# A change to a kernel

A Trainium2 kernel in raw Bass. Each change is traced through the code before it is run; then its result is given, and at the end why.

## The inputs

From the reference program:

~~~python
D_MODEL = 1024
BATCH = 1
SEQ = 256
DEPTH = 2
CTX_LEN = 256
GRID_W = 64
EPS = 1e-6
BR_WIDTH = D_MODEL // 2
N_BRANCH = 3
DA_SUB = 64
DA_VDIM = 2 * DA_SUB
DA_HEADS = BR_WIDTH // DA_VDIM
DA_QK = DA_HEADS * 2 * DA_SUB
BLOCK_Q = 128
ROPE_BASE = 10000.0
ROPE_NF = DA_SUB // 4
HY_WIDTH = BR_WIDTH
HY_SHORT = 3
HY_BANDS = 16
HY_EMB = 1 + 2 * HY_BANDS
HY_HIDDEN = 64
HY_TARGET = 1e-2
HY_FAST_DECAY = 0.3
HY_SLOW_DECAY = 1.5
HY_MIN_DECAY = math.log(HY_TARGET) / HY_SLOW_DECAY
HY_MAX_DECAY = math.log(HY_TARGET) / HY_FAST_DECAY
GM_WIDTH = BR_WIDTH
GM_GROUPS = 8
GM_CHUNK = 128
COL_K = 0
COL_V = COL_K + DA_QK
COL_Q = COL_V + BR_WIDTH
COL_GA = COL_Q + DA_QK
COL_HY = COL_GA + BR_WIDTH
COL_GB = COL_HY + 3 * HY_WIDTH
COL_GM = COL_GB + BR_WIDTH
COL_GC = COL_GM + 2 * GM_WIDTH
COL_MG = COL_GC + BR_WIDTH
COL_END = COL_MG + N_BRANCH * D_MODEL
DEPTH_2 = 1
HEAD_DIM = 64
ROPE_DIM = HEAD_DIM // 4
ROPE_THETA = 500000.0
NORM_EPS = 1e-6
ATTN_SCALE = HEAD_DIM ** -0.5
def setup_inputs(seed=0):
    out = dict(first_inputs(seed))
    for name, value in second_inputs(seed + 1).items():
        if name != "x":
            out[name + "_2"] = value
    return out
def setup_inputs(seed=0):
    import zlib
    import numpy as np
    out = dict(_drawn_inputs(seed))
    spreads = {}
    factors = {'ada_b': 2.77,
     'da_lambda': 6.628,
     'da_subln': 5.5,
     'hy_short_b': 3.892,
     'gm_ln_g': 8.0,
     'gm_ln_b': 8.0,
     'gm_bs': 3.044,
     'nsa_q_gain_2': 6.534,
     'nsa_kc_gain_2': 8.0,
     'nsa_ks_gain_2': 8.0,
     'nsa_kw_gain_2': 8.0,
     'nsa_pe_k_2': 8.0,
     'nsa_pe_v_2': 3.997,
     'moba_q_gain_2': 6.482,
     'moba_k_gain_2': 7.4,
     'g_ple_2': 3.849}
    for name, (base, spread) in spreads.items():
        noise = np.random.default_rng([zlib.crc32(name.encode()), seed]).standard_normal(out[name].shape)
        drawn = base * np.exp(spread * noise) if base else spread * noise
        out[name] = __import__('jax').numpy.asarray(drawn.astype(out[name].dtype))
    for name, factor in factors.items():
        out[name] = (out[name] * factor).astype(out[name].dtype)
    return out
~~~

## The kernel

This version passes the check below. Parts that the changes do not touch are left out, as marked.

~~~python
import math
from contextlib import ExitStack, contextmanager
import numpy as np
import concourse.bass as bass
from concourse import mybir
F32 = mybir.dt.float32
F32R = mybir.dt.float32r
I32 = mybir.dt.int32
ACT = mybir.ActivationFunctionType
ALU = mybir.AluOpType
AXX = mybir.AxisListType.X
P = 128
D = 1024
KT = D // P
TOK = 256
ALL = 2 * TOK
BR = 512
BT = BR // P
HEADS = 4
DEPTH = 2
EPS = 1e-6
RAW = 4
SPLIT = 4
AHEAD = 2
D_FF = 2816
FT = D_FF // P
NCMP = 15
NEG = -1e30
TWO_PI = 2.0 * math.pi
MAGIC = 1.5 * 2.0 ** 23
LAYER_TILES = 24 + 4 + 4 + 4 + 12 + 4 + 4 + 12 + 36 + 8
TILES = DEPTH * LAYER_TILES + 8 + 8 + 4 + 4 + 4 + 4 + 24 + 8 + 2 * FT + FT + 8 + 2
def pi_parts():
    parts, rest = [], TWO_PI
    for _ in range(3):
        scale = 2.0 ** (8 - math.ceil(math.log2(rest)))
        part = math.floor(rest * scale) / scale
        parts.append(part)
        rest -= part
    return parts + [float(np.float32(rest))]
class Count:
    def __init__(self, sem):
        self.sem, self.off, self.sym = sem, 0, None
    def value(self, k=0):
        v = self.off + k
        return v if self.sym is None else self.sym + v
class Line:
    def __init__(self, eng, sem):
        self.eng, self.count = eng, Count(sem)
    def mark(self, ins):
        ins.then_inc(self.count.sem, 1)
        self.count.off += 1
        return (self.count, self.count.value())
    def wait(self, *marks):
        for m in marks:
            if m is not None:
                self.eng.wait_ge(m[0].sem, m[1])
    def last(self):
        return (self.count, self.count.value())
    def settle(self):
        self.eng.wait_ge(self.count.sem, self.count.value())
class SquareSum:
    def __init__(self, p, n, tiles=KT):
        self.p, self.n, self.tiles, self.k = p, n, tiles, 0
        self.late, self.read = None, [None, None]
    def add(self, src, *waits, mark=None):
        p, k = self.p, self.k
        p.act.wait(self.read[k % 2], *waits)
        a = (mark or p.act.mark)(p.nc.scalar.activation(p.tmp[:, k % 2, 0:self.n], src, ACT.Square))
        self.flush()
        self.late = (k, a)
        self.k += 1
    def flush(self):
        if self.late:
            p, (k, a) = self.p, self.late
            p.pe.wait(a)
            self.read[k % 2] = p.pe.mark(p.nc.tensor.matmul(p.M[0][:, 0:self.n], p.mean_all, p.tmp[:, k % 2, 0:self.n], start=(k == 0), stop=(k == self.tiles - 1)))
            self.late = None
    def finish(self):
        self.flush()
        p = self.p
        return p.rsqrt(p.tmp[:, 2, 0:self.n], p.M[0][:, 0:self.n], self.read[(self.tiles - 1) % 2])
class Program:
    def __init__(self, nc, ctx, ins, out):
# ... lines 85 to 88 left out
        self.hi = Count(self.sem("tile_hi"))
        self.lo = Count(self.sem("tile_lo"))
# ... lines 91 to 97 left out
        self.ready = None
        self.G = [ctx.enter_context(nc.psum_tensor(f"gemm_bank{i}", [P, 512], F32)) for i in range(4)]
        self.M = [ctx.enter_context(nc.psum_tensor(f"misc_bank{i}", [P, 512], F32)) for i in range(4)]
# ... lines 101 to 105 left out
        self.hhi = sb("hhi", [P, KT, ALL], F32R)
        self.hlo = sb("hlo", [P, KT, ALL], F32R)
# ... lines 108 to 113 left out
        self.tmp = sb("tmp", [P, 5, ALL])
# ... lines 115 to 118 left out
    def sem(self, name):
        return self.ctx.enter_context(self.nc.semaphore(name))
    def sb(self, name, shape, dt=F32):
        return self.ctx.enter_context(self.nc.sbuf_tensor(name, shape, dt))
    def load(self, name, dst=None, src=None, dt=F32, eng=None):
        src = self.ins[name] if src is None else src
        if dst is None:
            dst = self.sb(name + "_sb", list(src.shape), dt)[:]
        s = self.sem("in_" + name)
        (eng or self.nc.scalar).dma_start(dst, src).then_inc(s, 16)
        self.loads[name] = (dst, s)
        return dst
    def need(self, line, *names):
        for n in names:
            line.eng.wait_ge(self.loads[n][1], 16)
# ... lines 134 to 152 left out
    def plus(self, v):
        return v if self.sym_tile is None else self.sym_tile + v
    def fill(self, n=1):
        while n and self.fillers:
            self.fillers.pop(0)()
            n -= 1
    def stream(self):
        sp, w, s_lo = self.nc.sync, self.ins["stream"], self.lo.sem
        for r in range(RAW):
            sp.dma_start(self.raw[:, r, :], w[r]).then_inc(self.arrived[r], 16)
        turns, rest = divmod(TILES - RAW, RAW)
        with sp.Fori(0, turns, 1) as i:
            for r in range(RAW):
                sp.wait_ge(s_lo, i * RAW + (r + 1))
                sp.dma_start(self.raw[:, r, :], w[i * RAW + (RAW + r)]).then_inc(self.arrived[r], 16)
        for r in range(rest):
            sp.wait_ge(s_lo, turns * RAW + r + 1)
            sp.dma_start(self.raw[:, r, :], w[turns * RAW + RAW + r]).then_inc(self.arrived[r], 16)
    def split(self):
# ... lines 172 to 176 left out
        turn = self.plus(t - r) if self.sym_tile is not None else t - r
        act.wait_ge(self.arrived[r], turn * (16 // RAW) + 16)
        if t >= SPLIT:
            act.wait_ge(self.used.sem, self.plus(t - SPLIT + 1))
        act.activation(self.whi[:, s, :], self.raw[:, r, :], ACT.Copy).then_inc(self.hi.sem, 1)
        dve.wait_ge(self.hi.sem, self.plus(t + 1))
        dve.tensor_tensor(self.wlo[:, s, :], self.raw[:, r, :], self.whi[:, s, :].bitcast(F32), ALU.subtract).then_inc(self.lo.sem, 1)
    def tile(self, products):
        self.split()
        t = self.used.off
        self.nc.tensor.wait_ge(self.lo.sem, self.plus(t + 1))
        s = t % SPLIT
        last = products(self.whi[:, s, :], self.wlo[:, s, :])
        last.then_inc(self.used.sem, 1)
        self.used.off += 1
        return (self.used, self.used.value())
    def bank(self):
        e = self.free.off
        if e >= 4:
            self.nc.tensor.wait_ge(self.free.sem, self.free.value(-3))
        return self.G[e % 4]
    def release(self, ins):
        ins.then_inc(self.free.sem, 1)
        self.free.off += 1
        return (self.free, self.free.value())
    def three(self, out, w_hi, w_lo, r_hi, r_lo, first, last):
        mm = self.nc.tensor.matmul
        mm(out, w_lo, r_hi, start=first, stop=False)
        mm(out, w_hi, r_lo, start=False, stop=False)
        return mm(out, w_hi, r_hi, start=False, stop=last)
    def feature_tile(self, n, rhs=None, col=0, nk=KT, bank=None):
        r_hi, r_lo = rhs or (self.hhi, self.hlo)
        def products(hi, lo):
            for k in range(nk):
                if self.ready:
                    self.pe.wait(self.ready[k])
                c = slice(col + k * P, col + (k + 1) * P)
                m = self.three(bank[:, 0:n], hi[:, c], lo[:, c], r_hi[:, k, 0:n], r_lo[:, k, 0:n], k == 0, k == nk - 1)
            self.ready = None
            return m
        return products
    def token_gemm(self, ntt, evacuate, width=512):
        banks = []
        def one(g):
            def run():
                if g == 0:
                    for j in range(ntt):
                        self.nc.tensor.wait_ge(self.free.sem, self.free.value(j - 3))
                        banks.append(self.G[(self.free.off + j) % 4])
                def products(hi, lo):
                    for kk in range(2):
                        k = 2 * g + kk
                        c = slice(kk * 512, kk * 512 + width)
                        for j in range(ntt):
                            tk = slice(j * P, (j + 1) * P)
                            m = self.three(banks[j][:, 0:width], self.hhi[:, k, tk], self.hlo[:, k, tk], hi[:, c], lo[:, c], k == 0, k == KT - 1)
                    return m
                u = self.tile(products)
                if g == 3:
                    self.act.wait(u)
                    for j in range(ntt):
                        self.release(evacuate(j, banks[j]))
            return run
        return [one(g) for g in range(4)]
    def feature_gemm(self, tiles, n, evacuate):
        def one(j):
            def run():
                b = self.bank()
                u = self.tile(self.feature_tile(n, bank=b))
                self.release(evacuate(j, b, u))
            return run
        return [one(j) for j in range(tiles)]
    def halves(self, hi, lo, src, scale=1.0, waits=()):
        self.act.wait(*waits)
        a = self.act.mark(self.nc.scalar.activation(hi, src, ACT.Copy, scale=scale))
        self.dve.wait(a)
        return self.dve.mark(self.nc.vector.scalar_tensor_tensor(lo, src, scale, hi.bitcast(F32), ALU.mult, ALU.subtract))
    def rsqrt(self, dst, src, mark, bias=None):
        p = dst.shape[0]
        self.act.wait(mark)
        a = self.act.mark(self.nc.scalar.activation(dst, src, ACT.Sqrt, bias=(self.eps if bias is None else bias)[0:p, :]))
        self.dve.wait(a)
        return self.dve.mark(self.nc.vector.reciprocal(dst, dst))
    def sine(self, dst, arg, tmp, mark, p, big=False, shift=0.0):
# ... lines 261 to 264 left out
        def go(ins):
            dve.mark(ins)
            dve.settle()
# ... lines 268 to 317 left out
    def modulation_gemm(self, l, rows):
        nc, act, pe, dve = self.nc, self.act, self.pe, self.dve
        banks = []
        def one(c, k):
            def run():
                if k == 0:
                    if c == 0:
                        pe.wait(self.cond_mark)
                    banks.clear()
                    for j in range(2):
                        if self.free.off + j >= 4:
                            nc.tensor.wait_ge(self.free.sem, self.free.value(j - 3))
                        banks.append(self.G[(self.free.off + j) % 4])
                def products(hi, lo):
                    for j in range(2):
                        m = self.three(banks[j][0:2, :], self.chi[:, k, :], self.clo[:, k, :], hi[:, j * 512:(j + 1) * 512], lo[:, j * 512:(j + 1) * 512], k == 0, k == KT - 1)
                    return m
                u = self.tile(products)
                if k == KT - 1:
                    act.wait(u)
                    if c:
                        act.wait(self.turned)
                    for j in range(2):
                        done = self.release(nc.scalar.activation(rows[:, j, :], banks[j][0:2, :], ACT.Copy))
                    b = self.bank()
                    pe.wait(done)
                    for m in range(8):
                        t = nc.tensor.transpose(b[:, 2 * m:2 * m + 2], rows[:, m // 4, (m % 4) * P:(m % 4 + 1) * P], self.ident[0:2, 0:2])
                    self.turned = pe.mark(t)
                    dve.wait(self.turned)
                    self.release(nc.vector.tensor_copy(self.mods[l][:, 8 * c:8 * c + 8, :], b[:, 0:16].rearrange("p (m s) -> p m s", s=2)))
# ... lines 349 to 356 left out
        def bc(name, n):
            return self.loads[name][0].unsqueeze(2).broadcast_to([P, n, 2])
# ... lines 359 to 363 left out
    def make_h(self, n, scaled, shift, r_mark):
# ... lines 365 to 369 left out
        marks, ready = [None] * KT, []
        for k in range(KT + 1):
            if k < KT:
                t = self.tmp[:, slots[k % 4], 0:n]
                if k >= 4:
                    dve.wait(ready[k - 4])
                scaled(k, t)
                marks[k] = dve.last()
# ... lines 378 to 396 left out
        self.ready = ready
        return ready[-1]
    def pre_norm(self, mod_mark, sums):
        v = self.nc.vector
        m = sums.finish()
        self.act.wait(mod_mark)
        def scaled(k, t):
            for s in range(2):
                c = slice(s * TOK, (s + 1) * TOK)
                self.dve.mark(v.scalar_tensor_tensor(t[:, c], self.x[:, k, c], self.A[:, k, s:s + 1], self.tmp[:, 2, c], ALU.mult, ALU.mult))
        return self.make_h(ALL, scaled, lambda k, s: self.mod[:, k, s:s + 1], m)
    def lam(self, l):
# ... lines 409 to 424 left out
        return e[:, 3:4]
    def rope(self, ap, n, cos, sin, perm, mark, bank, tmp):
        nc, v, dve = self.nc, self.nc.vector, self.dve
        self.pe.wait(mark)
        p = self.pe.mark(nc.tensor.matmul(bank[:, 0:n], perm, ap, start=True, stop=True))
        dve.wait(p)
        dve.mark(v.tensor_tensor(tmp[:, 0:n], bank[:, 0:n], sin, ALU.mult))
        dve.mark(v.tensor_tensor(ap, ap, cos, ALU.mult))
        dve.settle()
        return dve.mark(v.tensor_tensor(ap, ap, tmp[:, 0:n], ALU.add))
    def diff_attention(self, l, parts, Kt, Qt, V, neg_lam, marks):
        nc, v, dve, act, pe = self.nc, self.nc.vector, self.dve, self.act, self.pe
        st = self.stat
        S = (self.M[0], self.M[1])
# ... lines 439 to 443 left out
        def scores(u):
            (q_off, k_off, nkeys), h, i = units[u]
            q = slice(q_off + i * P, q_off + (i + 1) * P)
            pe.wait(exp_done[0])
            for m in range(2):
                r = slice(m * 64, (m + 1) * 64)
                p = pe.mark(nc.tensor.matmul(S[m][:, 0:nkeys], Qt[r, h, q], Kt[r, h, k_off:k_off + nkeys], start=True, stop=True))
            return p
        def softmax(u, s_mark):
            nkeys = units[u][0][2]
            c = 10 * (u % 2)
            dve.wait(s_mark)
            for m in range(2):
                dve.mark(v.tensor_reduce(st[:, c + m:c + m + 1], S[m][:, 0:nkeys], AXX, ALU.max, negate=True))
            dve.settle()
            act.wait(dve.mark(v.tensor_scalar(st[:, c + 2:c + 4], st[:, c:c + 2], 0.125, None, ALU.mult)))
            for m in range(2):
                exp_done[0] = act.mark(nc.scalar.activation(self.tmp[:, m, 0:nkeys], S[m][:, 0:nkeys], ACT.Exp, bias=st[:, c + 2 + m:c + 3 + m], scale=0.125, accum_out=st[:, c + 4 + m:c + 5 + m]))
        def weights(u):
            nkeys = units[u][0][2]
            c = 10 * (u % 2)
            dve.wait(exp_done[0])
            dve.mark(v.reciprocal(st[:, c + 6:c + 8], st[:, c + 4:c + 6]))
            dve.settle()
            dve.mark(v.tensor_tensor(st[:, c + 7:c + 8], st[:, c + 7:c + 8], neg_lam, ALU.mult))
            dve.mark(v.tensor_scalar(self.tmp[:, 0, 0:nkeys], self.tmp[:, 0, 0:nkeys], st[:, c + 6:c + 7], None, ALU.mult))
            dve.settle()
            dve.wait(w_read[0])
            return dve.mark(v.scalar_tensor_tensor(self.tmp[:, 2, 0:nkeys], self.tmp[:, 1, 0:nkeys], st[:, c + 7:c + 8], self.tmp[:, 0, 0:nkeys], ALU.mult, ALU.add))
        def turn(u, w_mark):
            nkt = units[u][0][2] // P
            pe.wait(w_mark, *wt_copied[-1:])
            for kt in range(nkt):
                p = nc.tensor.transpose(self.M[2][:, kt * P:(kt + 1) * P], self.tmp[:, 2, kt * P:(kt + 1) * P], self.ident)
            w_read[0] = pe.mark(p)
            act.wait(w_read[0], pv_done[0])
            i = units[u][2]
            wt_copied.append(act.mark(nc.scalar.activation(
                self.wt[:, 0:nkt, i * P:(i + 1) * P], self.M[2][:, 0:nkt * P].rearrange("p (k q) -> p k q", k=nkt), ACT.Copy)))
        def values(u):
            (q_off, k_off, nkeys), h, i = units[u]
            if i == 0:
                return
            nkt = nkeys // P
            pe.wait(wt_copied[-1], out_done[0])
            for kt in range(nkt):
                p = nc.tensor.matmul(self.M[3][:, 0:TOK], V[:, k_off // P + kt, h * P:(h + 1) * P], self.wt[:, kt, :], start=(kt == 0), stop=(kt == nkt - 1))
            pv_done[0] = pe.mark(p)
            act.wait(pv_done[0])
            out_done[0] = act.mark(nc.scalar.activation(self.y[:, h, q_off:q_off + TOK], self.M[3][:, 0:TOK], ACT.Copy))
# ... lines 494 to 661 left out
    def gmlp(self, l, ntt, marks):
# ... lines 663 to 684 left out
        freed = [None] * 4
        tm_read = [None] * 4
        for t in range(ntt):
            for j in range(BT):
                b = self.M[j]
                pe.wait(freed[j])
                p = pe.mark(nc.tensor.matmul(b[:, 0:2 * P], vt[:, t, j * P:(j + 1) * P], ws[:, 2 * j:2 * j + 2, :], start=True, stop=True))
                dve.wait(p)
# ... lines 693 to 701 left out
    def merge(self, branches, n, gated):
# ... lines 703 to 705 left out
        with self.roll(branches, tile=12, bank=8, act=8, dve=8) as i:
            rhs = gated(i)
            for pair in range(4):
                def terms(hi, lo):
                    for o in range(2):
                        nc.tensor.wait_ge(self.free.sem, self.free.value(o - 3))
                        b = self.G[(self.free.off + o) % 4]
                        for k in range(BT):
                            c = slice((o * BT + k) * P, (o * BT + k + 1) * P)
                            m = self.three(b[:, 0:n], hi[:, c], lo[:, c], rhs[0](k), rhs[1](k), k == 0, k == BT - 1)
                    return m
                self.tile(terms)
                for o in range(2):
                    e = self.free.off % 4
                    sel = self.M[e]
                    u = self.tile(self.feature_tile(n, bank=sel))
# ... lines 722 to 734 left out
    def evacuate(m, b, u):
        act.wait(u)
        o = p.arena[:, m, 0:n]
        a = act.mark(nc.scalar.activation(o, b[:, 0:n], ACT.Identity, bias=sw[:, m, 3:4], scale=sw[:, m, 1:2]))
        dve.wait(a)
        o3 = o.rearrange("p (s t) -> p s t", s=seqs)
        b3 = b[:, 0:n].rearrange("p (s t) -> p s t", s=seqs)
        dve.mark(v.scalar_tensor_tensor(o3[:, :, 1:TOK], b3[:, :, 0:TOK - 1], sw[:, m, 0:1], o3[:, :, 1:TOK], ALU.mult, ALU.add))
        dve.settle()
        return v.scalar_tensor_tensor(o3[:, :, 0:TOK - 1], b3[:, :, 1:TOK], sw[:, m, 2:3], o3[:, :, 0:TOK - 1], ALU.mult, ALU.add)
    return evacuate
def gate_tile(p, n, slot, yt, j):
    nc, v, dve, act = p.nc, p.nc.vector, p.dve, p.act
    b = p.bank()
    u = p.tile(p.feature_tile(n, bank=b))
# ... lines 750 to 758 left out
    hi, lo = p.arena_r[:, slot, 0:n], p.arena_r[:, slot + 4, 0:n]
# ... lines 760 to 762 left out
def rotary_tables(p, mark):
# ... lines 764 to 769 left out
    for slot, shift in ((6, math.pi / 2), (7, 0.0)):
# ... lines 771 to 775 left out
        m = p.sine(dst, arg, k, dve.last(), P, big=True, shift=shift)
        p.fill()
        dve.wait(m)
        out.append(dst)
    return out[0], out[1], m
def block1_layer(p, l, x_mark, sums):
    nc, v, dve, act, pe = p.nc, p.nc.vector, p.dve, p.act, p.pe
    last = l == DEPTH - 1
    n = TOK if last else ALL
    mod_mark = p.modulation(l)
    neg_lam = p.lam(l)
    h_mark = p.pre_norm(mod_mark, sums)
    K, Q, V = p.arena[:, 12:16, :], p.arena[:, 16:20, :], p.arena[:, 20:24, :]
    def copy_to(dst, width):
        def evacuate(j, b, u):
            act.wait(u)
            return nc.scalar.activation(dst[:, j, 0:width], b[:, 0:width], ACT.Copy)
        return evacuate
    p.fillers += p.feature_gemm(4, ALL, copy_to(K, ALL)) + p.feature_gemm(4, n, copy_to(Q, n))
    p.fillers += p.token_gemm(4, lambda j, b: nc.scalar.activation(V[:, j, :], b[:, :], ACT.Copy))
    nc.gpsimd.wait_ge(x_mark[0].sem, x_mark[1])
    p.fill()
    filter_marks = p.hyena_filter(l)
    if last:
        p.trig = rotary_tables(p, h_mark)
    p.fill(12)
    kqv = (p.free, p.free.value())
    p.need(dve, "rope")
    p.need(pe, "rope", "perm1", "ident")
    dve.wait(kqv)
    pe.wait(kqv, *filter_marks)
# ... lines 807 to 809 left out
    p.fillers += p.feature_gemm(12, n, short_conv(p, l, n))
    rope = p.loads["rope"][0]
    bank_read = [None] * 4
    for j in range(8):
        T = (K, Q)[j // 4]
        pe.wait(bank_read[j % 4])
        if j == 4:
            p.fill()
        m = bank_read[j % 4] = p.rope(T[:, j % 4, 0:TOK], TOK, rope[:, 0, :], rope[:, 1, :], p.loads["perm1"][0], kqv, p.M[j % 4], p.tmp[:, j % 2, :])
    parts = [(0, 0, ALL)] if last else [(0, 0, ALL), (TOK, TOK, TOK)]
    a = p.diff_attention(l, parts, K, Q, V, neg_lam, (m,))
    p.fill(12)
    hy_mark = (p.free, p.free.value())
    gu, vt = p.arena[:, 16:20, :], p.arena[:, 20:24, :]
    ntt = n // P
    def gelu_to(j, b, u):
        act.wait(u)
        return nc.scalar.activation(gu[:, j, 0:n], b[:, 0:n], ACT.Gelu)
# ... lines 828 to 834 left out
    p.load(f"gm_bs{l}", p.arena[:, 12, :].rearrange("p (j q) -> p j q", q=P), eng=nc.gpsimd)
    p.fill(8)
    gm = (p.free, p.free.value())
    act.wait(b_mark)
# ... lines 839 to 842 left out
    c_mark = p.gmlp(l, ntt, (gm, b_mark))
    p.fill(4 + 24)
    for line in (pe, act, dve):
        line.wait(c_mark)
# ... lines 847 to 851 left out
    def gated(i):
        return (lambda k: arenaR[:, i * 8 + k, 0:n]), (lambda k: arenaR[:, i * 8 + (4 + k), 0:n])
    return gated, n
def block1_out(p, n, m_mark):
# ... lines 856 to 858 left out
    pe.wait(m_mark)
    p.ready = [p.halves(p.hhi[:, k, 0:n], p.hlo[:, k, 0:n], p.y[:, k, 0:n], 0.5) for k in range(KT)]
    sums = SquareSum(p, n)
    for o in range(KT):
        b = p.bank()
        u = p.tile(p.feature_tile(n, bank=b))
# ... lines 865 to 880 left out
def second_norm(p, gain, sums):
    v = p.nc.vector
    p.need(p.dve, gain)
    g = p.loads[gain][0]
    m = sums.finish()
    return p.make_h(TOK, lambda k, t: p.dve.mark(v.scalar_tensor_tensor(t, p.x[:, k, 0:TOK], g[:, k:k + 1], p.tmp[:, 2, 0:TOK], ALU.mult, ALU.mult)), None, m)
class Compress:
    def __init__(self, p, z, which, X, xh, xl):
        self.p, self.z, self.which, self.X, self.xh, self.xl = p, z, which, X, xh, xl
    def prepare(self, *waits):
# ... lines 891 to 900 left out
        for g in range(2):
            for half in range(2):
                jj = slice(8 * half, 8 * half + 8)
                blocks = pair[:, g, 8 * half:8 * half + 8 * NCMP].rearrange("p (n b) -> p b n", b=8)
                dve.mark(v.tensor_tensor(self.X[:, jj, g * NCMP:(g + 1) * NCMP], blocks, pe_t[:, jj].unsqueeze(2).broadcast_to([P, 8, NCMP]), ALU.add))
        dve.settle()
        self.ready = p.halves(self.xh[:], self.xl[:], self.X, 1.0, (dve.last(),))
    def products(self):
        p = self.p
        b = p.bank()
        p.pe.wait(self.ready)
        for g in range(4):
            def products(hi, lo):
                for q in range(4):
                    jj, c = 4 * g + q, slice(q * 256, (q + 1) * 256)
                    r = p.three(b[0:2 * NCMP, 0:256], self.xh[:, jj, :], self.xl[:, jj, :], hi[:, c], lo[:, c], jj == 0, jj == 15)
                return r
            u = p.tile(products)
# ... lines 919 to 925 left out
        self.silu = p.dve.mark(p.nc.vector.scalar_tensor_tensor(self.rows, self.rows, 1.0, linear, ALU.add, ALU.mult))
    def turn(self, hid):
        p = self.p
        b = p.bank()
        p.pe.wait(self.silu)
        for o in range(2):
            t = p.nc.tensor.transpose(b[:, o * 2 * NCMP:(o + 1) * 2 * NCMP], self.rows[:, o * P:(o + 1) * P], p.ident[0:2 * NCMP, 0:2 * NCMP])
        self.turned = p.pe.mark(t)
        p.act.wait(self.turned)
        return p.release(p.nc.scalar.activation(hid, b[:, 0:4 * NCMP].rearrange("p (o n) -> p o n", o=2), ACT.Copy, scale=0.5))
class HeadTiles:
    SLOTS = [0, 1, 2, 3, 6, 7] + list(range(8, 16))
    def __init__(self, p, Z, cos, sin):
        self.p, self.Z, self.cos, self.sin = p, Z, cos, sin
        self.late, self.n, self.read = None, 0, [None, None]
        self.sq = p.tmp[:, 0, :].rearrange("p (b t) -> p b t", b=2)
        self.rot = p.tmp[:, 1, :].rearrange("p (b t) -> p b t", b=2)
        self.done = {}
    def tile(self):
        p, n = self.p, self.n
        act, L = p.nc.scalar, p.loads
        b = p.bank()
        u = p.tile(p.feature_tile(TOK, bank=b))
        z = self.Z[:, self.SLOTS[n], :]
        p.act.wait(u, self.read[n % 2])
        a = p.act.mark(act.activation(z, b[:, 0:TOK], ACT.Identity, bias=p.zero, scale=L["head_gain"][0][:, n:n + 1]))
        r = p.release(act.activation(self.sq[:, n % 2, :], b[:, 0:TOK], ACT.Square))
        self.flush()
        self.late = (n, z, a, r)
        self.n += 1
    def flush(self):
        if not self.late:
            return
        p, (n, z, a, r) = self.p, self.late
        nc, v, L = p.nc, p.nc.vector, p.loads
        self.late = None
        turned = p.M[2 + n % 2]
        p.pe.wait(a, r, self.done.get(n - 2))
        self.read[n % 2] = p.pe.mark(nc.tensor.matmul(p.M[0][0:32, 0:TOK], L["head_sum"][0][:, n, :], self.sq[:, n % 2, :], start=(n == 0), stop=(n == 13)))
        q = p.pe.mark(nc.tensor.matmul(turned[:, 0:TOK], L["perm2"][0], z, start=True, stop=True))
        p.dve.wait(q)
        p.dve.mark(v.tensor_tensor(self.rot[:, n % 2, :], turned[:, 0:TOK], self.sin, ALU.mult))
        p.dve.mark(v.tensor_tensor(z, z, self.cos, ALU.mult))
        p.dve.settle()
        self.done[n] = p.dve.mark(v.tensor_tensor(z, z, self.rot[:, n % 2, :], ALU.add))
    def spread(self, hr):
        p = self.p
        for m, n in enumerate((4, 5, 10, 11, 12, 13)):
            z = self.Z[:, self.SLOTS[n], :]
            s = p.M[2 + m % 2]
            p.pe.wait(self.done[n - 2] if m < 2 else self.done[("k", m - 2)])
            q = p.pe.mark(p.nc.tensor.matmul(s[:, 0:TOK], p.loads["head_spread"][0][:, n, :], hr, start=True, stop=True))
            p.dve.wait(q)
            p.dve.settle()
            self.done[("k", m)] = p.dve.mark(p.nc.vector.tensor_tensor(z, z, s[:, 0:TOK], ALU.mult))
            p.fill()
class Attention:
    def __init__(self, p, Z, kcT, vc, VM, VS, factor, gates, cmp_add, YN, YM, ident_r, tri_r):
        self.p, self.Z, self.kcT, self.vc, self.VM, self.VS = p, Z, kcT, vc, VM, VS
        self.factor, self.gates, self.cmp_add, self.YN, self.YM = factor, gates, cmp_add, YN, YM
        self.ident_r, self.tri_r = ident_r, tri_r
        self.steps = [(i, j, ab) for i in range(2) for j in range(4) for ab in range(2)]
        a = p.arena
        self.E = [a[:, 12 + ab, :].rearrange("p (b t) -> p b t", t=TOK) for ab in range(2)]
        self.E2 = a[:, 14, :].rearrange("p (b t) -> p b t", t=TOK)
        self.PT = [a[:, 15 + ab, :].rearrange("p (b k q) -> p b k q", b=2, k=2) for ab in range(2)]
        self.PT2 = a[:, 17, :].rearrange("p (b k q) -> p b k q", b=2, k=2)
        self.PTc = p.y[0:NCMP, 11, 0:2 * P].rearrange("p (b q) -> p b q", b=2)
        self.Ec = p.y[:, 11, 2 * P:2 * P + 32].rearrange("p (b n) -> p b n", b=2)
        self.diag = [p.x[:, 0:3, TOK + ab * P:TOK + ab * P + P] for ab in range(2)]
        self.stat = [p.stat[:, 12 * ab:12 * ab + 12] for ab in range(2)]
        self.scored, self.exped, self.scaled, self.turned, self.copied, self.out, self.freed = ({} for _ in range(7))
    def scores(self, s):
        i, j, ab = self.steps[s]
        p, mm = self.p, self.p.nc.tensor.matmul
        A, B = p.M[2 * ab], p.M[2 * ab + 1]
        nk = P * (i + 1)
        r, q_, own = slice(ab * 64, ab * 64 + 64), slice(i * P, (i + 1) * P), slice(i * P, nk)
        p.pe.wait(self.freed.get(s - 2))
        for kind, (qt, kt) in enumerate(((j, 6), (j, 7), (8 + j, 12 + j))):
            bank, c = (A, kind * nk) if kind < 2 else (B, 0)
            mm(bank[:, c:c + nk], self.Z[r, qt, q_], self.Z[r, kt, 0:nk], start=True, stop=False)
            mm(bank[:, c + i * P:c + nk], self.ident_r, self.tri_r, start=False, stop=True)
        mm(B[:, TOK:TOK + NCMP], self.Z[r, j, q_], self.kcT[r, 0, 0:NCMP], start=True, stop=False)
        self.scored[s] = p.pe.mark(mm(B[:, TOK:TOK + NCMP], p.ident, self.cmp_add[:, i, :], start=False, stop=True))
    def maxima(self, s):
        i, j, ab = self.steps[s]
        p, v, dve = self.p, self.p.nc.vector, self.p.dve
        A, B, st, nk = p.M[2 * ab], p.M[2 * ab + 1], self.stat[ab], P * (i + 1)
        dve.wait(self.scored[s])
        dve.settle()
        dve.mark(v.tensor_reduce(st[:, 0:2], A[:, 0:2 * nk].rearrange("p (b n) -> p b n", b=2), AXX, ALU.max, negate=True))
        dve.mark(v.tensor_reduce(st[:, 2:3], B[:, 0:nk], AXX, ALU.max, negate=True))
        dve.mark(v.tensor_reduce(st[:, 3:4], B[:, TOK:TOK + NCMP], AXX, ALU.max, negate=True))
        dve.settle()
        self.scored[s] = dve.mark(v.tensor_tensor(st[:, 0:4], st[:, 0:4], self.factor[:, i, j, ab, :], ALU.mult))
    def exponentials(self, s):
        i, j, ab = self.steps[s]
        p, act = self.p, self.p.act
        A, B, st, nk = p.M[2 * ab], p.M[2 * ab + 1], self.stat[ab], P * (i + 1)
        act.wait(self.scored[s], self.turned.get(s - 2))
        for c, (dst, src) in enumerate(((self.E[ab][:, 0, 0:nk], A[:, 0:nk]), (self.E[ab][:, 1, 0:nk], A[:, nk:2 * nk]),
                                        (self.E2[:, ab, 0:nk], B[:, 0:nk]), (self.Ec[:, ab, 0:NCMP], B[:, TOK:TOK + NCMP]))):
            self.exped[s] = act.mark(p.nc.scalar.activation(dst, src, ACT.Exp, bias=st[:, c:c + 1], scale=self.factor[:, i, j, ab, c:c + 1], accum_out=st[:, 4 + c:5 + c]))
    def weights(self, s):
        i, j, ab = self.steps[s]
        p, v, dve, st = self.p, self.p.nc.vector, self.p.dve, self.stat[ab]
        dve.wait(self.exped[s])
        dve.mark(v.tensor_scalar(st[:, 4:8], st[:, 4:8], 1e-30, None, ALU.max))
        dve.settle()
        dve.mark(v.reciprocal(st[:, 8:12], st[:, 4:8]))
        dve.settle()
        dve.mark(v.tensor_tensor(st[:, 8:12], st[:, 8:12], self.gates[:, i, j, ab, :], ALU.mult))
        dve.settle()
        dve.mark(v.tensor_tensor(self.diag[ab], p.ident.unsqueeze(1).broadcast_to([P, 3, P]), st[:, 8:11].unsqueeze(2).broadcast_to([P, 3, P]), ALU.mult))
        self.scaled[s] = dve.mark(v.tensor_scalar(self.Ec[:, ab, 0:NCMP], self.Ec[:, ab, 0:NCMP], st[:, 11:12], None, ALU.mult))
    def turn(self, s):
        i, j, ab = self.steps[s]
        p, mm = self.p, self.p.nc.tensor.matmul
        A, B = p.M[2 * ab], p.M[2 * ab + 1]
        p.pe.wait(self.scaled[s])
        for kind, (bank, src) in enumerate(((A, self.E[ab][:, 0, :]), (A, self.E[ab][:, 1, :]), (B, self.E2[:, ab, :]))):
            for kt in range(i + 1):
                c = (kind % 2) * TOK + kt * P
                mm(bank[:, c:c + P], src[:, kt * P:(kt + 1) * P], self.diag[ab][:, kind, :], start=True, stop=True)
        self.turned[s] = p.pe.mark(p.nc.tensor.transpose(B[0:NCMP, TOK:TOK + P], self.Ec[:, ab, 0:NCMP], p.ident))
        p.act.wait(self.turned[s], self.out.get(s - 2))
        act = p.nc.scalar.activation
        n = i + 1
        p.act.mark(act(self.PT[ab][:, :, 0:n, :], A[:, :].rearrange("p (b k q) -> p b k q", b=2, k=2)[:, :, 0:n, :], ACT.Copy))
        p.act.mark(act(self.PT2[:, ab, 0:n, :], B[:, 0:TOK].rearrange("p (k q) -> p k q", k=2)[:, 0:n, :], ACT.Copy))
        self.copied[s] = p.act.mark(act(self.PTc[:, ab, :], B[0:NCMP, TOK:TOK + P], ACT.Copy))
    def values(self, s):
        i, j, ab = self.steps[s]
        p, mm = self.p, self.p.nc.tensor.matmul
        A, B, o, q_ = p.M[2 * ab], p.M[2 * ab + 1], slice(ab * 64, ab * 64 + 64), slice(i * P, (i + 1) * P)
        hd = (2 * j + ab) * 64
        p.pe.wait(self.copied[s])
        mm(A[o, 0:P], self.vc[0:NCMP, o], self.PTc[:, ab, :], start=True, stop=False)
        for kind in range(2):
            for kt in range(i + 1):
                mm(A[o, 0:P], self.VS[:, kt, kind * P + ab * 64:kind * P + ab * 64 + 64], self.PT[ab][:, kind, kt, :], start=False, stop=(kind == 1 and kt == i))
        for kt in range(i + 1):
            m = mm(B[o, 0:P], self.VM[:, kt, hd:hd + 64], self.PT2[:, ab, kt, :], start=(kt == 0), stop=(kt == i))
        self.out[s] = p.pe.mark(m)
        p.dve.wait(self.out[s])
        p.dve.mark(p.nc.vector.tensor_copy(self.YN[o, j, q_], A[o, 0:P]))
        self.freed[s] = p.dve.mark(p.nc.vector.tensor_copy(self.YM[o, j, q_], B[o, 0:P]))
    def run(self):
        n = len(self.steps)
        for s in range(n + 1):
            if s < n:
                self.scores(s)
            if s:
                self.weights(s - 1)
            if s < n:
                self.maxima(s)
                self.exponentials(s)
            if s:
                self.turn(s - 1)
                self.p.fill()
                self.values(s - 1)
def block2(p, x_mark, sums):
    nc, v, dve, act, pe = p.nc, p.nc.vector, p.dve, p.act, p.pe
    pool = nc.gpsimd
    pool.wait_ge(x_mark[0].sem, x_mark[1])
    p.load("head_spread", p.shared[0:32, 0:1792].rearrange("p (a n) -> p a n", a=14), eng=pool)
    p.load("ck_w2", p.shared[:, 1792:1920].rearrange("p (a n) -> p a n", a=2), eng=pool)
    p.load("cv_w2", p.shared[:, 1920:2048].rearrange("p (a n) -> p a n", a=2), eng=pool)
    p.load("ple", p.y[:, 8, :], eng=pool)
    L = {k: m[0] for k, m in p.loads.items()}
    p.need(act, "head_gain", "causal")
    p.need(dve, "head_gain", "cmp_any")
    p.need(pe, "perm2", "head_sum", "head_spread", "block_mean", "ck_w2", "cv_w2", "cmp_add")
    cos, sin, trig_mark = p.trig
    dve.wait(x_mark, trig_mark)
    act.wait(x_mark)
# ... lines 1103 to 1106 left out
    Z = p.arena[:, 0:8, :].rearrange("p a (b t) -> p (a b) t", t=TOK)
    for z in (4, 5):
        b = p.bank()
        u = p.tile(p.feature_tile(TOK, bank=b))
# ... lines 1111 to 1113 left out
    X = p.y[:, 10, 0:32 * NCMP].rearrange("p (a n) -> p a n", a=16)
    xh, xl = p.sb("cmp_xh", [P, 16, 2 * NCMP], F32R), p.sb("cmp_xl", [P, 16, 2 * NCMP], F32R)
    hid = p.sb("cmp_hid", [P, 2, 2 * NCMP])[:]
    heads = HeadTiles(p, Z, cos, sin)
    ck, cv = Compress(p, Z[:, 4, :], "k", X, xh, xl), Compress(p, Z[:, 5, :], "v", X, xh, xl)
    b = p.M[1]
    ck.prepare(z_mark)
    for _ in range(3):
        heads.tile()
    ck.products()
    cv.prepare(ck.used)
    for _ in range(2):
        heads.tile()
    m = ck.turn(hid)
    heads.tile()
    pe.wait(m)
    kcT = p.sb("kc_t", [P, 2, 16])[:]
    kc, kc_r = kcT[:, 0, 0:NCMP], kcT[:, 1, 0:NCMP]
    for g in range(2):
        for o in range(2):
            q = nc.tensor.matmul(b[g * 64:g * 64 + 64, 0:NCMP], L["ck_w2"][:, o, :], hid[:, o, g * NCMP:(g + 1) * NCMP], start=(o == 0), stop=(o == 1))
        q = pe.mark(q)
    act.wait(q)
    act.mark(nc.scalar.activation(kc, b[:, 0:NCMP], ACT.Copy))
    kc_sq = act.mark(nc.scalar.activation(kc_r, b[:, 0:NCMP], ACT.Square))
    cv.products()
    for _ in range(2):
        heads.tile()
    pe.wait(kc_sq)
    kc_sum = pe.mark(nc.tensor.matmul(b[:, 0:NCMP], L["block_mean"], kc_r, start=True, stop=True))
    m = cv.turn(hid)
    heads.tile()
    pe.wait(m)
# ... lines 1147 to 1153 left out
    for _ in range(5):
        heads.tile()
    heads.flush()
    VM, VS = p.arena[:, 8:10, :], p.arena[:, 10:12, :]
    gate = p.sb("gate2", [P, 2, 24])[:]
    def values_gates(j, b):
        act.mark(nc.scalar.activation(VS[:, j, 0:256], b[:, 0:256], ACT.Copy))
        return nc.scalar.activation(gate[:, j, :], b[:, 256:280], ACT.Tanh, scale=0.5)
    p.fillers += p.token_gemm(2, lambda j, b: nc.scalar.activation(VM[:, j, :], b[:, :], ACT.Copy))
    p.fillers += p.token_gemm(2, values_gates, 280)
    sel = [p.arena[:, 18 + n // 2, (n % 2) * TOK:(n % 2) * TOK + TOK] for n in range(12)] + [p.y[:, n, TOK:ALL] for n in range(4, 8)]
    def branch_gate(n, b, u):
        act.wait(u)
        return nc.scalar.activation(sel[n], b[:, 0:TOK], ACT.Tanh, scale=0.5)
    p.fillers += p.feature_gemm(16, TOK, branch_gate)
    hr = p.tmp[0:32, 4, 0:TOK]
    act.wait(heads.read[1], kc_sum)
    act.mark(nc.scalar.activation(hr, p.M[0][0:32, 0:TOK], ACT.Sqrt, bias=p.eps[0:32, :]))
    a = act.mark(nc.scalar.activation(kc_r, b[:, 0:NCMP], ACT.Sqrt, bias=p.eps))
    dve.wait(a)
    m = dve.mark(v.reciprocal(hr, hr))
    dve.mark(v.reciprocal(kc_r, kc_r))
    dve.settle()
    kc_done = dve.mark(v.scalar_tensor_tensor(kc, kc, L["head_gain"][:, 14:15], kc_r, ALU.mult, ALU.mult))
    p.fill(2)
    pe.wait(m, vc_mark)
    for i in range(2):
        t = pe.mark(nc.tensor.transpose(b[:, 2 * P + 32 * i:2 * P + 32 * i + 32], hr[:, i * P:(i + 1) * P], p.ident[0:32, 0:32]))
    factor = p.x[:, 3, TOK:TOK + 64].rearrange("p (i j a c) -> p i j a c", i=2, j=4, a=2)
    gates = p.x[:, 3, TOK + 64:TOK + 128].rearrange("p (i j a c) -> p i j a c", i=2, j=4, a=2)
    dve.wait(t)
    for i in range(2):
        for c, row in ((0, 0), (1, 0), (2, 12), (3, 0)):
            rows = b[:, 2 * P + 32 * i + row:2 * P + 32 * i + row + 8].rearrange("p (j a) -> p j a", a=2)
            f = dve.mark(v.tensor_scalar(factor[:, i, :, :, c], rows, 0.125, None, ALU.mult))
    pe.wait(f)
    p.rope(kc, NCMP, cos[:, 31::16], sin[:, 31::16], L["perm2"], kc_done, b, p.tmp[:, 3, :])
    p.fill(2)
    heads.spread(hr)
    g_mark = (p.free, p.free.value())
    dve.wait(g_mark)
    dve.mark(v.tensor_scalar(gate, gate, 1.0, 0.5, ALU.add, ALU.mult))
    dve.mark(v.memset(gates[:, :, :, :, 2], 1.0))
    dve.settle()
    by_head = gate.rearrange("p i (a j k) -> p i j a k", a=2, j=4)
    for i in range(2):
        for c, k in ((0, 1), (1, 2)):
            dve.mark(v.tensor_copy(gates[:, i, :, :, c], by_head[:, i, :, :, k]))
        dve.mark(v.tensor_scalar(gates[:, i, :, :, 3], by_head[:, i, :, :, 0], L["cmp_any"][:, i:i + 1], None, ALU.mult))
    qk = dve.last()
    pe.wait(qk)
    act.wait(qk)
    YN = p.y[:, 0:2, :].rearrange("p a (b t) -> p (a b) t", t=TOK)
    YM = p.y[:, 2:4, :].rearrange("p a (b t) -> p (a b) t", t=TOK)
    att = Attention(p, Z, kcT, vc, VM, VS, factor, gates, L["cmp_add"], YN, YM, ident_r, tri_r)
    att.run()
    assert not p.fillers
    last = att.freed[15]
    act.wait(last)
    dve.settle()
    R = p.arena_r
    both = []
    for br, Y in enumerate((YN, YM)):
        both.append([p.halves(R[:, br * 8 + k, 0:TOK], R[:, br * 8 + 4 + k, 0:TOK], Y[:, k, :]) for k in range(BT)])
    dve.wait((p.free, p.free.value()))
    acc = p.arena[:, 0:8, TOK:ALL]
    ready = []
    for pair in range(4):
        for br in range(2):
            banks = [p.bank()]
            p.nc.tensor.wait_ge(p.free.sem, p.free.value(-2))
            banks.append(p.G[(p.free.off + 1) % 4])
            def terms(hi, lo):
                for o in range(2):
                    for k in range(BT):
                        if pair == 0:
                            pe.wait(both[br][k])
                        c = slice((o * BT + k) * P, (o * BT + k + 1) * P)
                        m = p.three(banks[o][:, 0:TOK], hi[:, c], lo[:, c], R[:, br * 8 + k, 0:TOK], R[:, br * 8 + 4 + k, 0:TOK], k == 0, k == BT - 1)
                return m
            u = p.tile(terms)
            dve.wait(u)
            for o in range(2):
                n = 2 * pair + o
                dst = p.tmp[:, o, 0:TOK] if br else acc[:, n, :]
                p.release(v.scalar_tensor_tensor(dst, sel[br * 8 + n], 1.0, banks[o][:, 0:TOK], ALU.add, ALU.mult))
        dve.wait((p.free, p.free.value()))
        for o in range(2):
            n = 2 * pair + o
            d = dve.mark(v.tensor_tensor(acc[:, n, :], acc[:, n, :], p.tmp[:, o, 0:TOK], ALU.add))
            dve.settle()
            ready.append(p.halves(p.hhi[:, n, 0:TOK], p.hlo[:, n, 0:TOK], acc[:, n, :], 0.5, (d,)))
    p.ready = ready
    sums = SquareSum(p, TOK)
    for o in range(KT):
        b = p.bank()
        u = p.tile(p.feature_tile(TOK, bank=b))
# ... lines 1251 to 1255 left out
    def ffn_pair(f):
        e = p.free.off % 4
        up, gt = p.bank(), p.M[e]
        ug = p.tile(p.feature_tile(TOK, bank=gt))
        uu = p.tile(p.feature_tile(TOK, bank=up))
# ... lines 1261 to 1282 left out
    def down(k, first, final):
        def products(hi, lo):
            for o in range(KT):
                c = slice(o * P, (o + 1) * P)
                m = p.three(out_banks[o][:, 0:TOK], hi[:, c], lo[:, c], ah[:, k, :], al[:, k, :], first, final)
            return m
        return p.tile(products)
# ... lines 1290 to 1305 left out
    ph, pl = R[:, 22, :], R[:, 23, :]
    m = p.halves(ph, pl, L["ple"])
    h = second_norm(p, "g_ple", sums)
    pe.wait(m)
    for o in range(KT):
        b = p.bank()
        u = p.tile(p.feature_tile(TOK, bank=b))
# ... lines 1313 to 1317 left out
    for g in range(2):
        def products(hi, lo):
            for o in range(4):
                for k in range(2):
                    c = slice((o * 2 + k) * P, (o * 2 + k + 1) * P)
                    t = slice(k * TOK, (k + 1) * TOK)
                    m = p.three(p.M[o][:, 0:TOK], hi[:, c], lo[:, c], ph[:, t], pl[:, t], k == 0, k == 1)
            return m
        u = p.tile(products)
# ... lines 1327 to 1337 left out
SMALL = ["norm_pre0", "norm_post0", "ada_b0", "norm_pre1", "norm_post1", "ada_b1", "lambda",
         "rope", "perm1", "subln0", "subln1", "hy_z"] + \
    [f"hy_{n}{l}" for l in range(2) for n in ("w1", "b1", "w2", "b2", "freq", "sw", "bias")] + \
    ["inv_freq", "head_gain", "causal", "cmp_add", "cmp_any", "perm2", "head_sum",
     "block_mean", "pe_k", "pe_v", "g_mix", "g_ffn", "g_ple"]
def program(nc, ins, out):
    with ExitStack() as ctx:
# ... lines 1345 to 1362 left out
        p.fillers += p.modulation_gemm(0, p.arena[0:2, 13:15, :])
        p.fill(8)
        for line in (p.act, p.dve, p.pe):
            p.need(line, "x", "ctx")
        sums = SquareSum(p, ALL)
        for k in range(KT):
            sums.add(p.x[:, k, :])
            p.fill()
        p.fill(8)
        x_mark = p.const
        for l in range(DEPTH):
# ... lines 1374 to 1380 left out
def _columns(w):
    k, n = w.shape
    return w.reshape(k // P, P, n // P, P).transpose(2, 1, 0, 3).reshape(n // P, P, k)
def _rows(w):
    return w.reshape(4, 2, P, 512).transpose(0, 2, 1, 3).reshape(4, P, 1024)
def _feat(a):
    t, f = a.shape
    return a.T.reshape(f // P, P, t).transpose(1, 0, 2)
def _vec(a):
    return a.reshape(-1, P).T
def _layout(i):
    tiles = []
    def merged(ws, gates):
        for w, g in zip(ws, gates):
            b, s = _columns(w), _columns(g)
            for pair in range(4):
                tiles.append(np.concatenate([b[2 * pair], b[2 * pair + 1]], axis=1)[None])
                tiles.append(s[2 * pair:2 * pair + 2])
    def ada(l):
        tiles.append(i["ada_w"][l].reshape(KT, P, 3, 1024).transpose(2, 0, 1, 3).reshape(24, P, 1024))
# ... lines 1401 to 1418 left out
    order = [h for j in range(4) for h in (j, 4 + j)]
    heads = np.concatenate([np.arange(h * 64, h * 64 + 64) for h in order])
    for c in (512, 640):
        tiles.append(_columns(w[:, c:c + P]))
    qk = np.concatenate([_columns(w[:, heads])] + [_columns(w[:, a:b]) for a, b in ((768, 896), (1024, 1152), (1304, 1816), (1816, 2328))])
    ck, cv = (i[n][0].reshape(4, 4, P, 256).transpose(0, 2, 1, 3).reshape(4, P, 1024) for n in ("nsa_ck_w1_2", "nsa_cv_w1_2"))
    tiles += [qk[0:3], ck, qk[3:6], cv, qk[6:14]]
# ... lines 1426 to 1429 left out
    tiles.append(_columns(w[:, 2840:4888]))
    ups = [_columns(u).reshape(4, 2, P, BR).transpose(0, 2, 1, 3).reshape(4, P, 1024) for u in (i["w_up_nsa_2"][0][heads], i["w_up_moba_2"][0])]
    tiles.append(np.stack(ups, axis=1).reshape(8, P, 1024))
    tiles.append(_columns(i["w_out_2"][0]))
    f = i["w_ffn_in_2"][0]
    g, u = _columns(f[:, :D_FF]), _columns(f[:, D_FF:])
    tiles.append(np.stack([g, u], axis=1).reshape(2 * FT, P, D))
# ... lines 1437 to 1462 left out
    a["head_gain"] = np.stack([np.tile(i[n][0], 2) for n in gains], axis=1)
# ... lines 1464 to 1470 left out
    a["rope"] = np.stack([np.cos(ang), np.sin(ang)], axis=1).astype(f)
    def rotation(half, width, rotated):
        m = np.zeros((P, P), f)
        for x in range(P):
            if x % 64 < rotated:
                if x % width < half:
                    m[x + half, x] = -1.0
                else:
                    m[x - half, x] = 1.0
        return m
# ... lines 1481 to 1502 left out
        for half in range(2):
# ... lines 1504 to 1508 left out
def kernel(**inputs):
    import concourse.bacc as bacc
    from concourse.bass_utils import run_bass_kernel_spmd
    arrays = _layout({n: np.asarray(x) for n, x in inputs.items()})
    nc = bacc.Bacc("TRN2", target_bir_lowering=False, num_devices=1)
    ins = {n: nc.dram_tensor(f"in_{n}", x.shape, mybir.dt.from_np(x.dtype), kind="ExternalInput").ap() for n, x in arrays.items()}
    out = nc.dram_tensor("out", (P, KT, TOK), F32, kind="ExternalOutput").ap()
    program(nc, ins, out)
    r = run_bass_kernel_spmd(nc, [{f"in_{n}": x for n, x in arrays.items()}], core_ids=[0])
    y = r.results[0]["out"]
    return y.transpose(2, 1, 0).reshape(1, TOK, D)
~~~

## The check

Each version is built for the chip and then run in the instruction-level simulator with its race detector on. The run must end, and the outputs must be finite and agree with the reference within bounds. A version can fail by a data race, a semaphore race, a deadlock, NaN or inf, wrong values, a read of memory that it has not written, or a refusal by the build. The simulator fills memory that was never written with NaN and refuses most reads of bytes that still belong to an earlier tile. The race detector takes semaphore waits and drains, with what follows from them, as order. Queue order serves between TensorE's matmuls and transposes, except in the row-tile case below; on another engine it does not order a compute instruction's write after an earlier compute instruction's read, whatever the distance. It also counts as data races, when nothing orders them, two engines on one PSUM bank and 32-partition quadrant, reads included; two matmuls from different row tiles of one tiling mode into one bank and quadrant; and two Pool instructions in which different Q7 cores both read or both write the same 16 partitions, the cores being counted from each operand's start partition. A wait on an engine's compute instruction covers its earlier compute instructions. Most reads of SBUF or PSUM bytes last written under another tensor's name are refused, padding included.

## Change 1, to the kernel above

~~~diff
--- before.py
+++ after.py
@@ -968,9 +968,10 @@
         p.dve.mark(v.tensor_tensor(z, z, self.cos, ALU.mult))
         p.dve.settle()
         self.done[n] = p.dve.mark(v.tensor_tensor(z, z, self.rot[:, n % 2, :], ALU.add))
-    def spread(self, hr):
+    def spread(self, hr, start, stop):
         p = self.p
-        for m, n in enumerate((4, 5, 10, 11, 12, 13)):
+        for m in range(start, stop):
+            n = (4, 5, 10, 11, 12, 13)[m]
             z = self.Z[:, self.SLOTS[n], :]
             s = p.M[2 + m % 2]
             p.pe.wait(self.done[n - 2] if m < 2 else self.done[("k", m - 2)])
@@ -994,6 +995,7 @@
         self.Ec = p.y[:, 11, 2 * P:2 * P + 32].rearrange("p (b n) -> p b n", b=2)
         self.diag = [p.x[:, 0:3, TOK + ab * P:TOK + ab * P + P] for ab in range(2)]
         self.stat = [p.stat[:, 12 * ab:12 * ab + 12] for ab in range(2)]
+        self.ready = {}
         self.scored, self.exped, self.scaled, self.turned, self.copied, self.out, self.freed = ({} for _ in range(7))
     def scores(self, s):
         i, j, ab = self.steps[s]
@@ -1071,19 +1073,24 @@
         p.dve.wait(self.out[s])
         p.dve.mark(p.nc.vector.tensor_copy(self.YN[o, j, q_], A[o, 0:P]))
         self.freed[s] = p.dve.mark(p.nc.vector.tensor_copy(self.YM[o, j, q_], B[o, 0:P]))
+        if i and ab:
+            p.dve.settle()
+            self.ready[j] = [p.halves(self.half(p.hhi, br, j), self.half(p.hlo, br, j), Y[:, j, :], 1.0, (self.freed[s],)) for br, Y in enumerate((self.YN, self.YM))]
+    @staticmethod
+    def half(h, br, k):
+        return h[:, br * BT + k, TOK:ALL]
     def run(self):
         n = len(self.steps)
         for s in range(n + 1):
+            if s:
+                self.weights(s - 1)
+                self.turn(s - 1)
             if s < n:
                 self.scores(s)
-            if s:
-                self.weights(s - 1)
-            if s < n:
                 self.maxima(s)
                 self.exponentials(s)
+            self.p.fill()
             if s:
-                self.turn(s - 1)
-                self.p.fill()
                 self.values(s - 1)
 def block2(p, x_mark, sums):
     nc, v, dve, act, pe = p.nc, p.nc.vector, p.dve, p.act, p.pe
@@ -1175,10 +1182,13 @@
     dve.mark(v.reciprocal(kc_r, kc_r))
     dve.settle()
     kc_done = dve.mark(v.scalar_tensor_tensor(kc, kc, L["head_gain"][:, 14:15], kc_r, ALU.mult, ALU.mult))
-    p.fill(2)
+    p.fill()
     pe.wait(m, vc_mark)
+    heads.spread(hr, 0, 3)
+    p.rope(kc, NCMP, cos[:, 31::16], sin[:, 31::16], L["perm2"], kc_done, b, p.tmp[:, 3, :])
     for i in range(2):
         t = pe.mark(nc.tensor.transpose(b[:, 2 * P + 32 * i:2 * P + 32 * i + 32], hr[:, i * P:(i + 1) * P], p.ident[0:32, 0:32]))
+    p.fill()
     factor = p.x[:, 3, TOK:TOK + 64].rearrange("p (i j a c) -> p i j a c", i=2, j=4, a=2)
     gates = p.x[:, 3, TOK + 64:TOK + 128].rearrange("p (i j a c) -> p i j a c", i=2, j=4, a=2)
     dve.wait(t)
@@ -1186,10 +1196,7 @@
         for c, row in ((0, 0), (1, 0), (2, 12), (3, 0)):
             rows = b[:, 2 * P + 32 * i + row:2 * P + 32 * i + row + 8].rearrange("p (j a) -> p j a", a=2)
             f = dve.mark(v.tensor_scalar(factor[:, i, :, :, c], rows, 0.125, None, ALU.mult))
-    pe.wait(f)
-    p.rope(kc, NCMP, cos[:, 31::16], sin[:, 31::16], L["perm2"], kc_done, b, p.tmp[:, 3, :])
-    p.fill(2)
-    heads.spread(hr)
+    heads.spread(hr, 3, 6)
     g_mark = (p.free, p.free.value())
     dve.wait(g_mark)
     dve.mark(v.tensor_scalar(gate, gate, 1.0, 0.5, ALU.add, ALU.mult))
@@ -1212,9 +1219,6 @@
     act.wait(last)
     dve.settle()
     R = p.arena_r
-    both = []
-    for br, Y in enumerate((YN, YM)):
-        both.append([p.halves(R[:, br * 8 + k, 0:TOK], R[:, br * 8 + 4 + k, 0:TOK], Y[:, k, :]) for k in range(BT)])
     dve.wait((p.free, p.free.value()))
     acc = p.arena[:, 0:8, TOK:ALL]
     ready = []
@@ -1227,9 +1231,9 @@
                 for o in range(2):
                     for k in range(BT):
                         if pair == 0:
-                            pe.wait(both[br][k])
+                            pe.wait(att.ready[k][br])
                         c = slice((o * BT + k) * P, (o * BT + k + 1) * P)
-                        m = p.three(banks[o][:, 0:TOK], hi[:, c], lo[:, c], R[:, br * 8 + k, 0:TOK], R[:, br * 8 + 4 + k, 0:TOK], k == 0, k == BT - 1)
+                        m = p.three(banks[o][:, 0:TOK], hi[:, c], lo[:, c], att.half(p.hhi, br, k), att.half(p.hlo, br, k), k == 0, k == BT - 1)
                 return m
             u = p.tile(terms)
             dve.wait(u)
~~~

### Trace

1. Hunks in order.
- `spread` takes `start, stop`, with `n` indexed from the tuple. Banks M[2] and M[3], keys `("k", m)`.
- `Attention.__init__` gains `self.ready = {}`.
- `values` adds, for `i and ab`, a settle and two `halves` from YN/YM row j into `hhi`/`hlo[:, br*4+j, 256:512]`.
- `run` puts `weights(s-1)`, `turn(s-1)` ahead of `scores(s)`, with a fill on every trip.
- `block2`: `fill(2)` becomes `fill()`. `spread(hr,0,3)` and `rope(kc…)` on `b` = M[1] now precede the two transposes into `b[:, 256:320]`, and a fill follows those. `pe.wait(f)`, the old rope and `fill(2)` go; `spread(hr,3,6)` stays.
- The `both` block over `R` is removed; the up-projection waits on `att.ready[k][br]` and reads the `hhi`/`hlo` halves.

2. Does the split `spread` keep its bank order? Trips 0 and 1 wait only `done[2]` and `done[3]`, while M[2], M[3] were last read by DVE for n=12, 13. `pe.wait(m, vc_mark)` stands before the call; m marks `reciprocal(hr, hr)`, later on DVE than the `done[13]` mark, so those reads are covered. m also covers `hr` itself. Trip 2 waits `("k",0)`; the second call's m=3 waits `("k",1)`, m=5 waits `("k",3)`. All keys exist by then. On DVE, `dve.settle()` precedes each multiply of `z`.

3. Filler counts. 4+4+16 = 24 fillers. Before `g_mark`: 1 + 3 + 1 + 3 = 8, so the eighth, which evacuates `values_gates`, has been issued, and `dve.wait(g_mark)` covers `gate`. `run` makes 17 trips with one fill each against 16 left, so `assert not p.fillers` holds. Tiles come off the stream in the same order, since no moved piece calls `p.tile` outside a filler.

4. The new order around M[1]. First, is the moved rope safe on entry? `self.pe.wait(mark)` takes `kc_done`, a DVE mark after `dve.wait(a)`, where a is ACT's Sqrt from `b[:, 0:NCMP]`. The earlier ACT read of M[1] is therefore ordered. The use of `b` by the value-compress lines is left out, with `vc_mark` waited; it is not needed here.

5. What follows the rope matmul on PE? Instructions as emitted:
- PE: matmul into `bank[:, 0:15]`, M[1], all 128 partitions, marked p.
- DVE: waits p, then `tensor_tensor(tmp[:, 0:n], bank[:, 0:n], sin, ALU.mult)`, which reads M[1] on all 128 partitions; then `ap*cos`, a settle, an add whose mark rope returns.
- PE: `t = pe.mark(nc.tensor.transpose(b[:, 256:288], hr[:, 0:128], ident))`, then the same into `b[:, 288:320]`. Outputs cover partitions 0-127 of M[1].

Between rope's matmul and the first transpose, is there a PE wait on DVE? The return value of `p.rope` is dropped, the `for i` loop has no wait, and the added `p.fill()` comes after the loop. The last PE waits are `m`, `vc_mark`, the spread's marks (at most `("k",0)`, or a filler's tile waits) and `kc_done`. Every one precedes rope's DVE read; indeed that read cannot begin until p, which PE itself raises immediately before the transposes.

6. Could disjoint columns save it? The read is columns 0-14 and the writes are columns 256-319, but both lie in one 2 KiB bank, `misc_bank1` being [P,512] F32. The Trainium skill's PSUM page says a TensorE write and a VectorE read on one bank and 32-partition quadrant collide whatever the addresses, and that the hardware does not arbitrate. All four quadrants are shared. In the prior order, transposes came first, `dve.wait(t)` and then `pe.wait(f)` separated them from rope, and only M[2]/M[3] followed. That separation went with `pe.wait(f)`. This pair is unordered on every schedule.

7. The factor reads: DVE waits t, reads `b[:, 256…]`, and M[1] is next written by `scores(0)` after `pe.wait(qk)`. The second spread and fillers use M[2], M[3] and G. Closed.

8. `run` reorder. Trip s=1: `weights(0)` waits `exped[0]`, `turn(0)` writes M[0], M[1]; `scores(1)` writes M[2], M[3]. Trip 2: `turn(1)` on M[2], M[3]; `scores(2)` waits `freed[0]`, produced by `values(0)` in trip 1. Overwriting `diag` in `weights(2)`: the prior reader is `turn(0)`, and ACT waited `turned[0]` before `exped[2]`, which DVE awaits. PT is guarded by `self.out.get(s - 2)`. Trip 16: weights, turn, fill, values of step 15. Each wait names an already emitted mark, so there is no cycle.

9. New halves. At s=9, 11, 13, 15 (i=1, ab=1; s-steps of i=1) `freed[s]` covers all writes of rows j of YN/YM, which are DVE instructions. ACT waits it; DVE settles and waits ACT's mark. Destination columns 256:512 are apart from the fillers' 0:256 operands. `pe.wait(att.ready[k][br])` covers the readers. The F32R operands keep the [P,256] shape. Closed.

10. Weighing: counts, the new halves and the reordered attention hold on the printed lines. The one fault is the pair in steps 5-6: DVE's rope read of M[1] against the first transpose into M[1], with nothing between. It needs no particular timing for a race detector. It is met before attention begins, and the values themselves need not change, so the forecast is a PSUM bank data race.

Verdict before the run: it fails with a data race (chance of passing: 3 in 100).

### Result

The version failed with a data race.

~~~text
PsumBankConflict: PSUM bank conflict (core 0): DVE READ(misc_bank1) and the earlier PE WRITE(misc_bank1) both use PSUM bank 5, partitions 0-31, and nothing orders them: the earlier instruction is PE instruction #5539 and engine DVE is only synchronized with PE instructions through #5537.
Prior Instruction I-9572 :  PE Matmult out=[dt.float32@misc_bank1_set+288:[[512, 128], [1, 32]]] in=[dt.float32@ident_sb_set:[[128, 32], [1, 32]], dt.float32@tmp_set+2176:[[2560, 32], [1, 128]]] start_tensor_calc=True stop_tensor_calc=True is_transpose=True tile_size=(32, 128) tile_position=(0, 0)  update:S[pe]++1
Current Instruction I-9567 : DVE TensorTensor wait:S[pe]>=276 out=[dt.float32@tmp_set+1536:[[2560, 128], [1, 15]]] in=[dt.float32@misc_bank1_set:[[512, 128], [1, 15]], dt.float32@x_set+3871:[[4096, 128], [16, 15]]] op=AluOpType.mult  update:S[dve]++1
~~~

## Trying a fix

Step 5 found it, step 6 why columns do not help: PE #5539 is the second transpose, at `misc_bank1_set+288`; I-9567 is the `sin` multiply in `p.rope`, with DVE covered only through #5537. The transposes must wait for the discarded mark that `p.rope` returns.

~~~diff
--- before.py
+++ after.py
@@ -1186,5 +1186,5 @@
     pe.wait(m, vc_mark)
     heads.spread(hr, 0, 3)
-    p.rope(kc, NCMP, cos[:, 31::16], sin[:, 31::16], L["perm2"], kc_done, b, p.tmp[:, 3, :])
+    pe.wait(p.rope(kc, NCMP, cos[:, 31::16], sin[:, 31::16], L["perm2"], kc_done, b, p.tmp[:, 3, :]))
     for i in range(2):
         t = pe.mark(nc.tensor.transpose(b[:, 2 * P + 32 * i:2 * P + 32 * i + 32], hr[:, i * P:(i + 1) * P], p.ident[0:32, 0:32]))
~~~

The mark is on the last DVE add of `rope`, so waiting for it on PE covers the earlier read of `misc_bank1`. That add needs only the rope matmul, already issued, so no cycle arises. Counts and tile order are untouched. The remaining risk is a second fault in the reordered attention or the `hhi`/`hlo` halves, hidden until now; the waits printed there appear to cover their banks and buffers, leaving mainly left-out lines in doubt. Chance of passing: 88 in 100.

The patched version passed the check.

The pass confirms that the transposes now wait for rope's read; the patched version was not run on a chip. The patch cures the fault. Rope's returned mark is on its final add, so PE also waits for the `cos` multiply and that add, which do not touch the bank. This gives up the overlap of those steps with the transposes. No part of the change is undone.

## Why change 1 failed

A VectorE read and a TensorE write in one bank and quadrant need an order, whichever columns they use: so the check and the PSUM page of the Trainium skill. Before the change, the transposes came ahead of rope, and `dve.wait(t)` ordered them before rope's read; `pe.wait(f)` kept rope's matmul behind the factor reads. The skill page says the hardware does not arbitrate such overlaps: it raises `PSUM_COLLISION` and readers mostly get wrong data. A chip is exposed whenever the two overlap.

The trace in hindsight. Right cause: steps 5 and 6 decided it, by listing the PE instructions after rope's matmul, finding no wait on DVE, and applying the bank and quadrant rule to disjoint columns. Recounted: 24 fillers, 8 used before `g_mark`, 16 left for 17 trips; new halves at s = 9, 11, 13, 15. Step 6 is wrong that the separation went with `pe.wait(f)`: for this pair it went when rope was moved ahead of the transposes. The message names the second transpose, where step 10 cites the first; both are unordered with the read. Step 4 set aside the left-out use of `b` and leaned on the printed waits. The patched version keeps the split `spread`, the reordered `run` and the new halves, so its pass agrees with steps 2, 3, 8 and 9. No second fault showed.

To carry over. When a change moves a helper that writes and reads a PSUM bank ahead of other TensorE writes to that bank and one of the same 32-partition quadrants, check that some wait orders the helper's VectorE or ScalarE read before those writes, even when the columns are disjoint.
